# A change to a kernel

A Trainium2 kernel in raw Bass. Each change is traced through the code before it is run; then its result is given, and at the end why.

## The inputs

From the reference program:

~~~python
D_MODEL = 1024
BATCH = 1
SEQ = 256
DEPTH = 1
DEC_BATCH = 8
DEC_SEQ = 8
PAST_LEN = 2048
PAGE_SIZE = 128
D_MIX = D_MODEL
D_CONV = D_MIX // 2
D_HGRN = D_MIX - D_CONV
CONV_WIDTH = 3
CONV_GROUPS = 8
HGRN_EXPAND = 128
HGRN_HEADS = D_HGRN // HGRN_EXPAND
DK = HGRN_EXPAND
DV = D_HGRN // HGRN_HEADS
CHUNK = 64
N_EXPERTS = 32
TOP_K = 4
D_FF = D_MODEL
SWIGLU_LIMIT = 7.0
SWIGLU_ALPHA = 1.702
EPS = 1e-6
D_PROJ = 3 * D_CONV + 4 * D_HGRN
kernel_name = "hybrid_shortconv_hgrn2_moe_step"
_drawn_inputs = setup_inputs
def setup_inputs(seed: int = 0) -> dict:
    key = jax.random.key(seed)
    ks = jax.random.split(key, 24)
    nrm = lambda k, s, sc: jax.random.normal(k, s, jnp.float32) * sc
    return {
        "x_prompt": nrm(ks[0], (BATCH, SEQ, D_MODEL), 1.0),
        "x_sample": nrm(ks[1], (DEC_BATCH, DEC_SEQ, D_MODEL), 1.0),
        "state_conv": nrm(ks[2], (DEPTH, DEC_BATCH, CONV_WIDTH - 1, D_CONV), 1.0),
        "state_hgrn": nrm(ks[3], (DEPTH, DEC_BATCH, HGRN_HEADS, DK, DV), 0.3),
        "lb_logits": nrm(ks[4], (DEPTH + 1, D_HGRN), 0.5),
        "norm_mix_w": 1.0 + nrm(ks[5], (DEPTH, D_MODEL), 0.02),
        "w_in": nrm(ks[6], (DEPTH, D_MODEL, D_PROJ), D_MODEL ** -0.5),
        "conv_w": nrm(ks[7], (DEPTH, CONV_WIDTH, D_CONV), CONV_WIDTH ** -0.5),
        "conv_b": nrm(ks[8], (DEPTH, D_CONV), 0.01),
        "gnorm_w": 1.0 + nrm(ks[9], (DEPTH, D_HGRN), 0.02),
        "w_out": nrm(ks[10], (DEPTH, D_MIX, D_MODEL), D_MIX ** -0.5),
        "norm_ffn_w": 1.0 + nrm(ks[11], (DEPTH, D_MODEL), 0.02),
        "router_w": nrm(ks[12], (DEPTH, D_MODEL, N_EXPERTS), D_MODEL ** -0.5),
        "router_b": nrm(ks[13], (DEPTH, N_EXPERTS), 0.01),
        "w_gate": nrm(ks[14], (DEPTH, N_EXPERTS, D_MODEL, D_FF), D_MODEL ** -0.5),
        "b_gate": nrm(ks[15], (DEPTH, N_EXPERTS, D_FF), 0.01),
        "w_up": nrm(ks[16], (DEPTH, N_EXPERTS, D_MODEL, D_FF), D_MODEL ** -0.5),
        "b_up": nrm(ks[17], (DEPTH, N_EXPERTS, D_FF), 0.01),
        "w_down": nrm(ks[18], (DEPTH, N_EXPERTS, D_FF, D_MODEL), D_FF ** -0.5),
        "b_down": nrm(ks[19], (DEPTH, N_EXPERTS, D_MODEL), 0.01),
        "final_norm_w": 1.0 + nrm(ks[20], (D_MODEL,), 0.02),
    }
def setup_inputs(seed=0):
    import zlib
    import numpy as np
    out = dict(_drawn_inputs(seed))
    spreads = {}
    factors = {'b_gate': 8.0, 'b_up': 22.028, 'b_down': 8.0, 'final_norm_w': 8.622}
    for name, (base, spread) in spreads.items():
        noise = np.random.default_rng([zlib.crc32(name.encode()), seed]).standard_normal(out[name].shape)
        drawn = base * np.exp(spread * noise) if base else spread * noise
        out[name] = __import__('jax').numpy.asarray(drawn.astype(out[name].dtype))
    for name, factor in factors.items():
        out[name] = (out[name] * factor).astype(out[name].dtype)
    return out
~~~

## The kernel

This version passes the check below. Parts that the changes do not touch are left out, as marked.

~~~python
import concourse.bass as bass
from concourse import mybir
from contextlib import ExitStack
def hybrid_shortconv_hgrn2_moe_step(nc, A):
    f32, bf16, u8 = mybir.dt.float32, mybir.dt.bfloat16, mybir.dt.uint8
    i32, u32 = mybir.dt.int32, mybir.dt.uint32
    ALU, ACT, AX = mybir.AluOpType, mybir.ActivationFunctionType, mybir.AxisListType
    D = 1024
    KT = D // 128
    NP, NSEQ, LS = 256, 8, 8
    NT = NP + NSEQ * LS
    TOK = [(0, 128), (128, 128), (256, 64)]
    NH = 4
    E = 32
    SLOTS = 64
    ROUNDS = NT // SLOTS
    TOPK = 4
    LIMIT, ALPHA, EPS = 7.0, 1.702, 1e-6
    NLEV = 7
    NR = 16
    W_CHUNK = {"f": (0, 8), "q": (2, 6), "i": (4, 10), "g": (6, 12), "cg": (10, 2), "vc": (12, 4), "bg": (14, 0)}
    L_S0, L_BIAS, L_WOUT, L_EXP = 8, 16, 18, 22
    LPE = 12
    PER_BODY = 4
    BODIES = E // PER_BODY
    NO_RING_SEM = {0, 1, 8, 9}
    def ring_value(L):
        special = (L_S0, L_S0 + 1, L_BIAS, L_BIAS + 1)
        return 16 * sum(1 for q in range(L % NR, L + 1, NR) if q not in special)
    UNITS = ([("f", h) for h in range(NH)] + [("q", h) for h in range(NH)]
             + [("i", c, b) for c in range(2) for b in range(3)] + [("g", h) for h in range(NH)]
             + [("cg", c) for c in range(NH)] + [("vc", c) for c in range(NH)] + [("bg", c) for c in range(NH)])
    UIDX = {u: n for n, u in enumerate(UNITS)}
    STEPS = ([("lev", l, p) for l in range(NLEV + 1) for p in range(2)] + [("cross",)] + [("o", h) for h in range(NH)]
             + [("ss", h) for h in range(NH)] + [("ktok",), ("stp",)] + [("sts", h) for h in range(NH)])
    SCHED = []
# ... lines 37 to 43 left out
    LGB = [5, 0, 1]
    def load_done(L):
        for kind, (l0, _) in W_CHUNK.items():
            if l0 <= L < l0 + 2:
                return 1 + (UIDX[(kind, L - l0, 2)] if kind == "i" else UIDX[(kind, 2 * (L - l0) + 1)])
    ctx = ExitStack()
    with ctx:
        def sb(name, shape, dt=f32):
            return ctx.enter_context(nc.sbuf_tensor(name, shape, dt))
        def sem(name):
            return ctx.enter_context(nc.semaphore(name))
# ... lines 55 to 60 left out
        def view(region, at, pattern=None, **kw):
            n = 1
            for v in kw.pop("shape"):
                n *= v
            ap = region[:, at:at + n]
            return ap.rearrange(pattern, **kw) if pattern else ap
        hT = view(R1, 0, "p (k t) -> p k t", shape=(8, NT), k=8)
        qP = view(R1, 2560, "p (h t) -> p h t", shape=(4, NT), h=4)
        kS = view(R1, 3840, "p (h t) -> p h t", shape=(4, NT), h=4)
        vSel = [view(R1, at, "p (b d) -> p b d", shape=(8, 128), b=8) for at in (2560, 3584)]
        h2p = R1[:, 0:4608].bitcast(bf16).rearrange("p (s b d) -> p s b d", s=3, b=3)
# ... lines 72 to 83 left out
        h2f = view(R3, 0, "p (b d) -> p b d", shape=(2, D), b=2)
# ... lines 85 to 88 left out
        ga, gs, gu, gt, xgs, xgT, hidT, ysb, hid = [view(R3, 512 * n, shape=(512,)) for n in range(9)]
# ... lines 90 to 93 left out
        G = view(R4, 1536, "p (b s) -> p b s", shape=(3, 128), b=3)
        oh = view(R4, 1536, "p (b k e) -> p b k e", shape=(3, TOPK, E), b=3, k=TOPK)
        GT = view(R4, 1920, "p (n t) -> p n t", shape=(2, NT), n=2)
# ... lines 97 to 102 left out
        levMask = sb("levMask", [128, NLEV, 128], u8)
# ... lines 104 to 114 left out
        st = sb("st", [128, 24])
# ... lines 116 to 121 left out
        comb = sb("comb", [128, 3, E + 1])
# ... lines 123 to 126 left out
        P = sb("P", [128, 3, SLOTS], bf16)
        eh = sb("eh", [128, 2, SLOTS], bf16)
        ps = ctx.enter_context(nc.psum_tensor("ps", [128, 8, 512], f32))
        def banks(a, n, rows, cols):
            return ps[0:rows, a:a + n, 0:cols]
        ringIn = [sem(f"ring_in{s}") for s in range(NR)]
# ... lines 133 to 145 left out
        ssq2Done, root2Done, x2TOut, exDone, partDone = (sem("ssq2"), sem("root2"), sem("x2T_out"), sem("ex_done"),
                                                          sem("part_done"))
        sigDone, xgOut, gtOut, hidTOut, yEvac = sem("sig_done"), sem("xg_out"), sem("gt_out"), sem("hidT_out"), sem("y_evac")
        finSq, finRoot = sem("fin_sq"), sem("fin_root")
        step = sem("dve_step")
        parOut, scaleDone, hTOut, levOut, kScaled = sem("par_out"), sem("scale_done"), sem("hT_out"), sem("lev_out"), sem("k_scaled")
        f8Out, mixDone, stPOut, stSOut = sem("f8_out"), sem("mix_done"), sem("stp_out"), sem("sts_out")
        x2Done, resid, lgOut, mxDone, selDone, posOut = (sem("x2_done"), sem("resid"), sem("lg_out"), sem("mx_done"),
                                                         sem("sel_done"), sem("pos_out"))
        h2Parts, roundsDone, histOut, epsOut, maskOut = sem("h2_parts"), sem("rounds_done"), sem("hist_out"), sem("eps_out"), sem("mask_out")
        prep, prepG, aDone, uDone, tDone, hidDone, xgTOut, accDone = (sem("prep"), sem("prep_gates"), sem("a_done"), sem("u_done"), sem("t_done"),
                                                               sem("hid_done"), sem("xgT_out"), sem("acc_done"))
        posShift, zeroed, moeDone, finDone = sem("pos_shift"), sem("zeroed"), sem("moe_done"), sem("fin_done")
        lastMM = sem("last_mm")
        aloneP, aloneV, aloneT = sem("alone_pool"), sem("alone_dve"), sem("alone_pe")
        warm = sem("warm")
        vSelDone, s0Scaled, tailIn, biasDone, biasPart, biasRest, ehDone = (sem("vsel_done"), sem("s0_scaled"), sem("tail_in"),
                                                                  sem("bias_done"), sem("bias_part"), sem("bias_rest"), sem("eh_done"))
        w_in = A["w_in"][0].rearrange("(k p) n -> p k n", p=128)
        w_out = A["w_out"][0].rearrange("(k p) n -> p k n", p=128)
        w_exp = [A[n][0].rearrange("e (k p) n -> e p k n", p=128) for n in ("w_gate", "w_up", "w_down")]
        b_exp = [A[n][0] for n in ("b_gate", "b_up", "b_down")]
        s0 = ring[:, L_S0:L_S0 + 2, :].rearrange("p s (n d) -> p (s n) d", d=128)
        s0v = s0.rearrange("p (b h) d -> p b h d", h=NH)
        biasRaw = ring[:, L_BIAS % NR:L_BIAS % NR + 2, :].rearrange("p s n -> p (s n)")
        def slot_k(L, cols):
            return ring[:, L % NR, :].rearrange("p (k n) -> p k n", n=cols)
        START = 1
        def credit(eng, *sems):
            for s in sems:
                eng.sem_inc(s, START)
        def further_rounds(eng, one_round):
            rounds = eng.value_load(roundsT[0:1, :], min_val=1, max_val=ROUNDS)
            with eng.If(rounds > 1):
                with eng.Fori(1, ROUNDS) as r:
                    with eng.If(rounds > r):
                        one_round(r)
                        eng.nop()
                    with eng.Else():
                        eng.nop()
                eng.nop()
            with eng.Else():
                eng.nop()
        block = ctx.enter_context(nc.Block())
        @block.sync
        def _(sp):
            def load_expert(e, j, s):
                m, c = divmod(j, 4)
                sp.dma_start(ring[:, s, :].rearrange("p (k n) -> p k n", n=D),
                             w_exp[m][e, :, 2 * c:2 * c + 2, :]).then_inc(ringIn[s], 16)
            def load_in(L, col):
                sp.dma_start(slot_k(L, 256), w_in[:, :, 256 * col:256 * col + 256]).then_inc(ringIn[L % NR], 16)
            for b, (t0, n) in enumerate(TOK):
                src = A["x_prompt"][0, t0:t0 + n, :] if b < 2 else A["x_sample"].rearrange("s t d -> (s t) d")
                sp.dma_start(x[0:n, b, :], src).then_inc(xIn[b], 16)
            sp.dma_start(consts[:], A["consts"]).then_inc(constIn, 16)
            for kind in ("f", "q", "i", "g"):
# ... lines 203 to 215 left out
            for n in range(LPE * PER_BODY):
                L = L_EXP + n
# ... lines 218 to 229 left out
            def body(first, it):
                for n in range(LPE * PER_BODY):
                    sp.wait_ge(wUsed, (first + (n - NR + 1)) + it * (LPE * PER_BODY) + START)
                    load_expert(it * PER_BODY + n // LPE, n % LPE, (L_EXP + n) % NR)
# ... lines 234 to 236 left out
            def all_loads(r):
                with sp.Fori(0, BODIES) as it:
                    body(r * (LPE * E), it)
            further_rounds(sp, all_loads)
            yp = A["y_prompt"][0].rearrange("(b p) d -> b p d", p=128)
            for b, (t0, n) in enumerate(TOK):
                sp.wait_ge(finDone, b + 1)
                dst = yp[b] if b < 2 else A["y_sample"].rearrange("s t d -> (s t) d")
                sp.dma_start(dst, yout[0:n, b, :]).then_inc(yOut, 16)
# ... lines 246 to 250 left out
        def _(pool):
# ... lines 252 to 254 left out
            for h in range(NH):
# ... lines 256 to 262 left out
                pool.tensor_tensor(vSel[h % 2][0:64], v[0:64, 2, 128 * h:128 * h + 128].unsqueeze(1).broadcast_to([64, 8, 128]),
                                   seqMask[0:64, :].unsqueeze(2).broadcast_to([64, 8, 128]), ALU.mult).then_inc(vSelDone, 1)
                pool.tensor_tensor(s0v[:, :, h, :], s0v[:, :, h, :], f8[:, h, :].unsqueeze(2).broadcast_to([128, 8, 128]),
                                   ALU.mult).then_inc(s0Scaled, 1)
            pool.wait_ge(stSOut, NH)
            pool.dma_start(A["new_hgrn_sample"][0].rearrange("b h k v -> k (b h) v"), s0).then_inc(s0Out, 16)
            for n in range(2):
                pool.wait_ge(unitOut[n], len(UNITS) // 2)
            pool.tensor_copy(tail[:, :, 0:2], u[:, :, NP:NP + 2])
            pool.tensor_copy(tail[:, :, 2:18].rearrange("p c (s w) -> p c s w", w=2),
                             u[:, :, NP + 2:].rearrange("p c (s w) -> p c s w", w=10)[:, :, :, 8:10]).then_inc(tailIn, 1)
            pool.wait_ge(woutMM, 3)
            pool.dma_start(fnw, A["final_norm_w"].partition_broadcast(128)).then_inc(fnwIn, 16)
            hf2 = h2f[0:64, 0, :]
            pool.wait_ge(partDone, 5)
            pool.wait_ge(resid, 5)
            pool.tensor_tensor(hf2, hf2, h2p[0:64, 0, 2, :], ALU.subtract).then_inc(resid, 1)
            pool.wait_ge(partDone, 6)
            pool.wait_ge(resid, 6)
            pool.tensor_tensor(h2p[0:64, 2, 2, :], hf2, h2p[0:64, 1, 2, :], ALU.subtract).then_inc(h2Parts, 1)
            def pick(value, par):
                pool.sem_inc(aloneP, 1)
                pool.tensor_copy(eh[:, par, :], expCol[:, value].broadcast_to([128, SLOTS])).then_inc(ehDone, 1)
            pool.wait_ge(tailIn, 1)
            def one_round(r):
                pool.wait_ge(ehDone, r * (E + 1) + START)
                pool.wait_ge(wUsed, r * (LPE * E) + START)
                pick(slice(0, 1), 0)
                with pool.Fori(0, BODIES) as it:
                    for j in range(PER_BODY):
                        pool.wait_ge(wUsed, r * (LPE * E) + (it * (LPE * PER_BODY) + LPE * j) + START)
                        pick(bass.ds(it * PER_BODY + (j + 1), 1), (j + 1) % 2)
# ... lines 295 to 298 left out
        def _(act):
# ... lines 300 to 303 left out
            act.wait_ge(epsOut, 1)
            act.activation(st[:, 22:23], epsT[:], ACT.Sqrt).then_inc(warm, 1)
            for b, (t0, n) in enumerate(TOK):
                act.wait_ge(xIn[b], 16)
                if b:
                    act.wait_ge(ssqDone, b)
                act.activation(junk[0:n], x[0:n, b, :], ACT.Square, accum_out=st[0:n, b:b + 1]).then_inc(ssqDone, 1)
                act.wait_ge(ssqDone, b + 1)
                act.activation(st[0:n, 3 + b:4 + b], st[0:n, b:b + 1], ACT.Sqrt, bias=epsT[0:n, :], scale=1.0 / D)\
# ... lines 313 to 315 left out
            for item in SCHED:
# ... lines 317 to 322 left out
                if kind == "f":
                    h = item[1]
                    act.activation(fdec[:, h, :], src, ACT.Sigmoid)
                    act.activation(kS[:, h, :], src, ACT.Sigmoid, scale=-1.0).then_inc(out, 1)
                elif kind == "q":
                    act.activation(q[:, item[1], :], src, ACT.Copy).then_inc(out, 1)
                elif kind == "i":
                    _, c, b = item
# ... lines 331 to 374 left out
            def root2(b):
                t0, n = TOK[b]
                act.wait_ge(x2Done, b + 1)
                if b == 2:
                    act.wait_ge(h2Parts, 1)
                act.activation(h2f[0:n, b % 2, :], x[0:n, b, :], ACT.Square, accum_out=st[0:n, 9 + b:10 + b]).then_inc(ssq2Done, 1)
                act.wait_ge(ssq2Done, b + 1)
                act.activation(st[0:n, 12 + b:13 + b], st[0:n, 9 + b:10 + b], ACT.Sqrt, bias=epsT[0:n, :], scale=1.0 / D)\
                   .then_inc(root2Done, 1)
            def part(b, p):
                n = TOK[b][1]
                act.wait_ge(resid, 2 * b + p + 1)
                act.activation(h2p[0:n, p, b, :], h2f[0:n, b % 2, :], ACT.Copy).then_inc(partDone, 1)
            def exps(b):
                act.wait_ge(mxDone, b + 1)
                act.activation(ex[:, b, :], lg[:, b, 0:4], ACT.Exp).then_inc(exDone, 1)
            def bring_table(func, n):
                act.wait_ge(warm, n)
                act.activation(st[:, 22:23], epsT[:], func).then_inc(warm, 1)
            bring_table(ACT.Sqrt, 1)
            root2(0)
# ... lines 396 to 409 left out
            def one_round(r):
                p0, e0 = r * (E + 1), r * E
                def prefetch(m, scattered, par):
                    act.wait_ge(xgMM, m + 1 + START)
                    act.wait_ge(xgTMM, m + START)
                    act.activation(xgs, ps[:, 3, :], ACT.Copy).then_inc(xgOut, 1)
                    act.wait_ge(gtMM, m + 1 + START)
                    act.wait_ge(scatMM, scattered + START)
                    act.activation(GT[:, par, :], ps[:, 5, 0:NT], ACT.Copy).then_inc(gtOut, 1)
                prefetch(p0, e0 * 3, 0)
                with act.Fori(0, BODIES) as it:
                    for j in range(PER_BODY):
                        e = e0 + (it * PER_BODY + j)
                        m = p0 + (it * PER_BODY + (j + 1))
                        act.wait_ge(aDone, e + 1 + START)
                        act.wait_ge(hidDone, e + START)
                        act.activation(gs, ga, ACT.Sigmoid, scale=ALPHA).then_inc(sigDone, 1)
                        prefetch(m, e * 3 + 3, (j + 1) % 2)
                        act.wait_ge(hidTMM, e + 1 + START)
                        act.wait_ge(wUsed, e * LPE + START)
                        act.activation(hidT, ps[:, 4, :], ACT.Copy).then_inc(hidTOut, 1)
                        act.wait_ge(wUsed, e * LPE + LPE + START)
                        act.wait_ge(scatMM, e * 3 + 3 + START)
                        act.activation(ysb, ps[:, 2, :], ACT.Copy).then_inc(yEvac, 1)
            one_round(0)
            act.wait_ge(roundsDone, 1)
# ... lines 436 to 446 left out
        def _(dve):
            count = {}
            def did(ins, s=step):
                ins.then_inc(s, 1)
                count[s.name] = count.get(s.name, 0) + 1
                return s, count[s.name]
            def need(*done):
                for s, n in done:
                    dve.wait_ge(s, n)
            credit(dve, posShift, prep, prepG, aDone, uDone, tDone, hidDone, xgTOut, accDone)
            TT, TS, STT = dve.tensor_tensor, dve.tensor_scalar, dve.scalar_tensor_tensor
# ... lines 458 to 472 left out
            LB, CW, CB, GN, NM, NF = 0, 8, 20, 24, 28, 36
# ... lines 474 to 495 left out
            for item in SCHED:
# ... lines 497 to 509 left out
                elif kind == "vc":
# ... lines 511 to 516 left out
                    TT(us[:, :, 2:10], src[:, NP:NT].rearrange("p (s w) -> p s w", w=8),
                       cv[:, c, NP:NT].rearrange("p (s w) -> p s w", w=8), ALU.mult).then_inc(unitOut[n % 2], 1)
                elif kind == "bg":
                    c = item[1]
# ... lines 521 to 532 left out
                    need(done)
                    TT(mixT[:, c, :], src[:, 0:NT], cv[:, c, :], ALU.mult).then_inc(unitOut[n % 2], 1)
                elif kind == "lev":
                    _, l, p = item
# ... lines 537 to 547 left out
                        for m in mq:
                            dve.wait_ge(unitOut[m % 2], m // 2 + 1)
                        fp[p] = did(TT(pairs(qP, p), pairs(q, p), pairs(fdec, p), ALU.mult), levOut)
                    else:
                        size = 1 << (l - 1)
                        for hh in range(2):
                            m_ = levMask[:, l - 1, :].unsqueeze(1).broadcast_to([128, 2, 128])
                            last = did(dve.copy_predicated(outT[:, hh], m_, tiles[:, hh]))
                        if l <= 3:
                            m_ = levMask[0:64, l - 1, 0:64].unsqueeze(1).broadcast_to([64, 2, 64])
                            last = did(dve.copy_predicated(outS, m_, smp))
                        need(last, fp[p])
                        cols = NT if size <= 4 else NP
                        blk = lambda ap: pairs(ap, p)[:, :, 0:cols].rearrange("p h (b two t) -> p h b two t", two=2, t=size)
                        nb = cols // (2 * size)
                        fv, qv, kv = blk(fdec), blk(qP), blk(kS)
                        shape = [128, 2, nb, size]
# ... lines 565 to 587 left out
            b3 = bias3.rearrange("p m d -> p (m d)")
            TT(biasRaw[64:128, 0:3 * D], biasRaw[64:128, 0:3 * D], b3[64:128], ALU.subtract).then_inc(biasRest, 1)
            dve.wait_ge(biasPart, 2)
            dve.wait_ge(biasRest, 1)
            TT(biasRaw[96:128, 0:3 * D], biasRaw[96:128, 0:3 * D], b3[96:128], ALU.subtract).then_inc(biasRest, 1)
            WB = [0, 2, 4]
            def add_mixer(b):
                t0, n = TOK[b]
                dve.wait_ge(woutMM, b + 1)
                if b < 2:
                    TT(x[0:n, b, :], x[0:n, b, :], ps[0:n, WB[b]:WB[b] + 2, :].rearrange("p a n -> p (a n)"), ALU.add)\
                        .then_inc(x2Done, 1)
                else:
                    did(TT(x[0:n, b, 0:512], x[0:n, b, 0:512], ps[0:n, WB[b], :], ALU.add))
                    TT(x[0:n, b, 512:1024], x[0:n, b, 512:1024], ps[64:64 + n, WB[b], :], ALU.add).then_inc(x2Done, 1)
            def norm_rows(b):
                t0, n = TOK[b]
                dve.wait_ge(x2TMM, b + 1)
                if b:
                    dve.wait_ge(lgMM, b)
                dve.tensor_copy(x2T[:, :, 0:n], ps[:, 6:8, :].rearrange("p a (k t) -> p (a k) t", t=128)[:, :, 0:n])\
                    .then_inc(x2TOut, 1)
                dve.wait_ge(root2Done, b + 1)
                need(did(dve.reciprocal(st[0:n, 15 + b:16 + b], st[0:n, 12 + b:13 + b])))
                dve.wait_ge(x2Done, b + 1)
                TS(h2f[0:n, b % 2, :], x[0:n, b, :], st[0:n, 15 + b:16 + b], None, ALU.mult).then_inc(resid, 1)
            def remainders(b):
                n, hf = TOK[b][1], h2f[0:TOK[b][1], b % 2, :]
                dve.wait_ge(partDone, 2 * b + 1)
                TT(hf, hf, h2p[0:n, 0, b, :], ALU.subtract).then_inc(resid, 1)
                dve.wait_ge(partDone, 2 * b + 2)
                dve.wait_ge(resid, 2 * b + 2)
                did(TT(h2p[0:n, 2, b, :], hf, h2p[0:n, 1, b, :], ALU.subtract), h2Parts)
            def choose(b):
                n = TOK[b][1]
                four = [128, TOPK, E]
                dve.wait_ge(lgMM, b + 1)
                need(did(STT(lg[0:n, b, :], ps[0:n, LGB[b], E * b:E * b + E], st[0:n, 15 + b:16 + b], rb[0:n, :], ALU.mult, ALU.add)))
                need(did(dve.max(mx[0:n, b, :], lg[0:n, b, :])))
                need(did(dve.max_index(mi[0:n, b, :], mx[0:n, b, :], lg[0:n, b, :])))
                did(TS(lg[0:n, b, 0:4], mx[0:n, b, 0:4], mx[0:n, b, 0:1], None, ALU.subtract), mxDone)
                need(did(dve.tensor_copy(mif[0:n, b, :], mi[0:n, b, :])))
                need(did(TT(oh[:, b], expId.unsqueeze(1).broadcast_to(four), mif[:, b, 0:4].unsqueeze(2).broadcast_to(four),
                            ALU.is_equal)))
                dve.tensor_reduce(sel[0:n, b, :], oh[0:n, b].rearrange("p k e -> p e k"), AX.X, ALU.max).then_inc(selDone, 1)
            def weigh(b0, b1):
                nb = b1 - b0
                dve.wait_ge(exDone, b1)
                e_, s_, o_ = ex[:, b0:b1, :], st[:, 18 + b0:18 + b1], oh[:, b0:b1]
                need(did(dve.tensor_reduce(s_, e_, AX.X, ALU.add)))
                need(did(dve.reciprocal(s_, s_)))
                need(did(TT(e_, e_, s_.unsqueeze(2).broadcast_to([128, nb, 4]), ALU.mult)))
                need(did(TT(o_, o_, e_.unsqueeze(3).broadcast_to([128, nb, TOPK, E]), ALU.mult)))
                did(dve.tensor_reduce(comb[:, b0:b1, 0:E], o_.rearrange("p b k e -> p b e k"), AX.X, ALU.add))
            add_mixer(0)
            norm_rows(0)
            remainders(0)
            add_mixer(1)
            choose(0)
            norm_rows(1)
            remainders(1)
            weigh(0, 1)
            add_mixer(2)
            norm_rows(2)
            choose(1)
            choose(2)
            did(dve.memset(GT[:, 1, :], 0.0))
            did(dve.memset(ysb, 0.0), zeroed)
            weigh(1, 3)
            for b, (t0, n) in enumerate(TOK):
                dve.wait_ge(posMM, 3)
                dve.wait_ge(selDone, b + 1)
                did(STT(posm[0:n, b, 0:E], ps[0:n, 5, 128 + E * b:128 + E * b + E], 1.0, sel[0:n, b, :], ALU.add, ALU.mult), posOut)
            dve.wait_ge(posOut, 3)
            dve.wait_ge(stOut, 16)
            dve.wait_ge(tailOut, 32)
            def count_rounds():
                need(did(dve.tensor_reduce(cmax[0:1, :], ps[0:1, 5, 256:256 + E], AX.X, ALU.max)))
                need(did(TS(st[0:1, 0:8], roundStart[0:1, :], cmax[0:1, 0:1], None, ALU.is_lt)))
                need(did(dve.tensor_reduce(cmax[0:1, :], st[0:1, 0:8], AX.X, ALU.add)))
                did(dve.tensor_copy(roundsT[0:1, :], cmax[0:1, :]), roundsDone)
            def one_round(r):
                p0, e0 = r * (E + 1), r * E
                def prepare(m, col):
                    dve.wait_ge(xgMM, m + START)
                    for b, (t0, n) in enumerate(TOK):
                        ins = TS(P[0:n, b, :], iota2[0:n, 0:SLOTS], posm[0:n, b, col], None, ALU.is_equal)
                    ins.then_inc(prep, 1)
                    dve.wait_ge(gtMM, m + START)
                    for b, (t0, n) in enumerate(TOK):
                        ins = TS(G[0:n, b, :], iota2[0:n, :], posm[0:n, b, col], comb[0:n, b, col], ALU.is_equal, ALU.mult)
                    ins.then_inc(prepG, 1)
                def gathered(m):
                    dve.wait_ge(xgTMM, m + 1 + START)
                    TT(xgT.rearrange("p (c a s) -> p c a s", c=4, a=2),
                       ps[:, 3, :].rearrange("p (c a s) -> p c a s", c=4, a=2),
                       par[:, NF:NF + 8].rearrange("p (a c) -> p c a", a=2).unsqueeze(3).broadcast_to([128, 4, 2, SLOTS]),
                       ALU.mult).then_inc(xgTOut, 1)
                def add_rows(e):
                    for b, (t0, n) in enumerate(TOK):
                        dve.wait_ge(scatMM, e * 3 + (b + 1) + START)
                        dve.wait_ge(accDone, e * 3 + b + START)
                        TT(x[0:n, b, :], x[0:n, b, :], ps[0:n, 6:8, :].rearrange("p a n -> p (a n)"), ALU.add)\
                            .then_inc(accDone, 1)
                dve.wait_ge(posShift, r + START)
                prepare(p0, slice(0, 1))
                if isinstance(r, int):
                    count_rounds()
                gathered(p0)
                with dve.Fori(0, BODIES) as it:
                    for j in range(PER_BODY):
                        e = e0 + (it * PER_BODY + j)
                        m = p0 + (it * PER_BODY + (j + 1))
                        prepare(m, bass.ds(it * PER_BODY + (j + 1), 1))
                        add_rows(e)
                        dve.wait_ge(wUsed, e * LPE + 4 + START)
                        TS(ga, ps[:, 0, :], LIMIT, None, ALU.min).then_inc(aDone, 1)
                        dve.wait_ge(wUsed, e * LPE + 8 + START)
                        TS(gu, ps[:, 1, :], LIMIT, -LIMIT, ALU.min, ALU.max).then_inc(uDone, 1)
                        dve.wait_ge(aDone, e + 1 + START)
                        dve.wait_ge(uDone, e + 1 + START)
                        STT(gt, gu, 1.0, ga, ALU.add, ALU.mult).then_inc(tDone, 1)
                        dve.wait_ge(sigDone, e + 1 + START)
                        dve.wait_ge(tDone, e + 1 + START)
                        dve.wait_ge(hidTMM, e + START)
                        TT(hid, gt, gs, ALU.mult).then_inc(hidDone, 1)
                        gathered(m)
                dve.wait_ge(prep, p0 + (E + 1) + START)
                dve.sem_inc(aloneV, 1)
                TS(posm[:], posm[:], -float(SLOTS), None, ALU.add).then_inc(posShift, 1)
                dve.wait_ge(accDone, (e0 + E) * 3 + START)
                dve.wait_ge(xgTOut, (r + 1) * (E + 1) + START)
                dve.sem_inc(aloneV, 1)
# ... lines 721 to 724 left out
            def final_scale(b):
                n = TOK[b][1]
                dve.wait_ge(finRoot, b + 1)
                need(did(dve.reciprocal(st[0:n, 6 + b:7 + b], st[0:n, 3 + b:4 + b])))
                STT(yout[0:n, b, :], x[0:n, b, :], st[0:n, 6 + b:7 + b], fnw[0:n], ALU.mult, ALU.mult).then_inc(finDone, 1)
            for b, (t0, n) in enumerate(TOK):
                dve.wait_ge(lastMM, b + 1)
                TT(x[0:n, b, :], x[0:n, b, :], ps[0:n, 2 * b:2 * b + 2, :].rearrange("p a n -> p (a n)"), ALU.add).then_inc(moeDone, 1)
                if b:
                    final_scale(b - 1)
            dve.wait_ge(moeDone, 3)
            final_scale(2)
        @block.tensor
        def _(pe):
            MM, TR = pe.matmul, pe.transpose
# ... lines 740 to 755 left out
            for item in SCHED:
                kind = item[0]
                if item in UIDX:
# ... lines 759 to 762 left out
                    if kind == "i":
                        _, c, b = item
                        t0, nt = TOK[b]
                        L = l0 + c
# ... lines 767 to 777 left out
                elif kind == "lev":
# ... lines 779 to 782 left out
                                m = UIDX[(kk, h)]
                                pe.wait_ge(unitOut[m % 2], m // 2 + 1)
                        pe.wait_ge(kScaled, 2 * p + 2)
                    else:
                        pe.wait_ge(levOut, 2 * (l - 1) + p + 1)
                    src = q if l == 0 else qP
                    for hh in range(2):
                        h = 2 * p + hh
                        for b in range(2):
                            ins = MM(ps[:, 2 + h, 128 * b:128 * b + 128], kS[:, h, 128 * b:128 * b + 128],
                                     src[:, h, 128 * b:128 * b + 128], start=True, stop=True)
                        if l <= 3:
                            ins = MM(ps[0:64, 2 + h, NP:NT], kS[:, h, NP:NT], src[:, h, NP:NT], start=True, stop=True)
                    ins.then_inc(levMM, 1)
                elif kind == "cross":
                    pe.wait_ge(levOut, 2 * (NLEV + 1))
                    for h in range(NH):
                        ins = MM(ps[:, 6, 128 * h:128 * h + 128], kS[:, h, 0:128], qP[:, h, 128:256], start=True, stop=True)
                    ins.then_inc(levMM, 1)
# ... lines 802 to 816 left out
                elif kind == "ss":
                    h = item[1]
                    pe.wait_ge(oSq, h + 1)
                    if h >= 2:
                        pe.wait_ge(oRoot, h - 1)
                    MM(ps[:, 6 + h % 2, 0:NT], ones, sc[:, h, 0:NT], start=True, stop=True).then_inc(ssMM, 1)
                elif kind == "ktok":
                    pe.wait_ge(oRoot, NH)
# ... lines 825 to 850 left out
            def tails():
                pe.wait_ge(tailIn, 1)
                for c in range(4):
                    ins = TR(ps[0:18, 7, 128 * c:128 * c + 128], tail[:, c, :], ident)
                ins.then_inc(tailMM, 1)
            def wout(b, k_tiles):
                t0, n = TOK[b]
                for k in k_tiles:
                    L = L_WOUT + k // 2
                    w = slot_k(L, D)[:, k % 2, :]
                    if b == 0 and k % 2 == 0:
                        pe.wait_ge(ringIn[L % NR], ring_value(L))
                    for half in range(2):
                        dst = ps[0:n, 2 * b + half, :] if b < 2 else ps[64 * half:64 * half + 64, 4, :]
                        ins = MM(dst, mixT[:, k, t0:t0 + n], w[:, 512 * half:512 * half + 512], start=(k == 0), stop=(k == KT - 1))
                if k == KT - 1:
                    ins.then_inc(woutMM, 1)
            def turn_x2(b):
                t0, n = TOK[b]
                pe.wait_ge(x2Done, b + 1)
                if b:
                    pe.wait_ge(x2TOut, b)
                else:
                    pe.wait_ge(tailTOut, 1)
                for k in range(KT):
                    ins = TR(ps[:, 6 + k // 4, 128 * (k % 4):128 * (k % 4) + n], x[0:n, b, 128 * k:128 * k + 128], ident[0:n, 0:n])
                ins.then_inc(x2TMM, 1)
            def logits(b):
                t0, n = TOK[b]
                pe.wait_ge(x2TOut, b + 1)
                for k in range(KT):
                    ins = MM(ps[0:n, LGB[b], E * b:E * b + E], x2T[:, k, 0:n], rw[:, k, :], start=(k == 0), stop=(k == KT - 1))
                ins.then_inc(lgMM, 1)
            def positions(b):
                t0, n = TOK[b]
                pe.wait_ge(selDone, b + 1)
                for a in range(b):
                    MM(ps[0:n, 5, 128 + E * b:128 + E * b + E], onesb[:, 0:n], sel[:, a, :], start=(a == 0), stop=False)
                ins = MM(ps[0:n, 5, 128 + E * b:128 + E * b + E], trib[0:n, 0:n], sel[0:n, b, :], start=(b == 0), stop=True)
                if b == 2:
                    for a, (_, na) in enumerate(TOK):
                        ins = MM(ps[:, 5, 256:256 + E], onesb[0:na, :], sel[0:na, a, :], start=(a == 0), stop=(a == 2))
                ins.then_inc(posMM, 1)
            pe.wait_ge(mixDone, NH)
            pe.wait_ge(unitOut[0], len(UNITS) // 2)
            pe.wait_ge(unitOut[1], len(UNITS) // 2)
            wout(0, range(KT))
            tails()
# ... lines 899 to 906 left out
            wout(2, range(KT // 2, KT))
            logits(1)
            turn_x2(2)
            logits(2)
            for b in range(3):
                positions(b)
            pe.wait_ge(h2Parts, 2)
            pe.wait_ge(biasDone, 1)
            pe.wait_ge(zeroed, 1)
            def one_round(r):
                p0, e0 = r * (E + 1), r * E
                def gather(m):
                    pe.wait_ge(prep, m + 1 + START)
                    pe.wait_ge(xgTOut, m + START)
                    for b, (t0, n) in enumerate(TOK):
                        if b == 2:
                            pe.wait_ge(h2Parts, 3)
                        for part in range(3):
                            for half in range(2):
                                ins = MM(ps[64 * half:64 * half + 64, 3, :], P[0:n, b, :],
                                         h2p[0:n, part, b, 512 * half:512 * half + 512],
                                         start=(b == 0 and part == 0), stop=(b == 2 and part == 2))
                    ins.then_inc(xgMM, 1)
                def turn_gates(m):
                    pe.wait_ge(roundsDone, 1)
                    pe.wait_ge(prepG, m + 1 + START)
                    pe.wait_ge(gtOut, m + START)
                    for b, (t0, n) in enumerate(TOK):
                        ins = TR(ps[:, 5, t0:t0 + n], G[0:n, b, :], ident[0:n, 0:n])
                    ins.then_inc(gtMM, 1)
                def turn(m):
                    pe.wait_ge(xgOut, m + 1 + START)
                    for c in range(4):
                        ins = TR(ps[:, 3, 128 * c:128 * c + 128], xgs[:, 128 * c:128 * c + 128], ident)
                    ins.then_inc(xgTMM, 1)
                def scatter(b, e, par):
                    t0, n = TOK[b]
                    pe.wait_ge(accDone, e * 3 + b + START)
                    if n == 64:
                        pe.sem_inc(aloneT, 1)
                    for half in range(2):
                        ins = MM(ps[0:n, 6 + half, :], GT[64 * half:64 * half + 64, par, t0:t0 + n],
                                 ysb[64 * half:64 * half + 64, :], start=True, stop=True)
                    ins.then_inc(scatMM, 1)
# ... lines 951 to 965 left out
                            if k // 2 < len(between):
                                between[k // 2]()
                half_c = lambda ap: (lambda k: ap[:, 128 * (k % 4) + 64 * (k // 4):128 * (k % 4) + 64 * (k // 4) + 64])
                gather(p0)
                turn_gates(p0)
                turn(p0)
                with pe.Fori(0, BODIES) as it:
                    for j in range(PER_BODY):
                        e = e0 + (it * PER_BODY + j)
                        m0 = p0 + (it * PER_BODY + j)
                        m = p0 + (it * PER_BODY + (j + 1))
                        def scatter_before(b, e=e, m0=m0, j=j):
                            if b == 0:
                                pe.wait_ge(yEvac, e + START)
                                pe.wait_ge(gtOut, m0 + START)
                            scatter(b, e, (j + 1) % 2)
# ... lines 982 to 1011 left out
_IN = ["x_prompt", "x_sample", "state_conv", "state_hgrn", "w_in", "w_out", "router_w", "router_b", "w_gate", "b_gate",
       "w_up", "b_up", "w_down", "b_down", "final_norm_w"]
_ROWS = ["lb_logits", "conv_w", "conv_b", "gnorm_w", "norm_mix_w", "norm_ffn_w"]
_OUT = [("y_prompt", (1, 256, 1024)), ("y_sample", (8, 8, 1024)), ("new_conv_prompt", (1, 1, 2, 512)),
        ("new_hgrn_prompt", (1, 1, 4, 128, 128)), ("new_conv_sample", (1, 8, 2, 512)),
        ("new_hgrn_sample", (1, 8, 4, 128, 128))]
def _constants():
    import numpy as np
    p = np.arange(128)
    slots = np.tile(np.arange(1, 65), 2)
    pick = (p[:, None] % 32 == np.arange(34)[None]) & (p[:, None] // 32 != 1)
    parts = [np.eye(128), p[:, None] < p[None], np.ones((128, 128)), np.broadcast_to(slots, (128, 128)), pick,
             np.broadcast_to(64 * np.arange(8), (128, 8)), p[:, None] // 8 == np.arange(8)[None],
             np.broadcast_to(np.arange(32), (128, 32))]
    consts = np.ascontiguousarray(np.concatenate([a.astype(np.float32) for a in parts], axis=1))
    s, t = p[:, None], p[None]
    lev = [(s // (2 * n) == t // (2 * n)) & (s // n % 2 == 0) & (t // n % 2 == 1) for n in (1, 2, 4, 8, 16, 32, 64)]
    return consts, np.ascontiguousarray(np.stack(lev, axis=1).astype(np.float32))
def kernel(**inputs):
# ... lines 1031 to 1037 left out
    aps = {n: nc.dram_tensor("in_" + n, a.shape, mybir.dt.from_np(a.dtype), kind="ExternalInput").ap()
           for n, a in arrays.items()}
    for n, shape in _OUT:
        aps[n] = nc.dram_tensor(n, shape, mybir.dt.float32, kind="ExternalOutput").ap()
# ... lines 1042 to 1045 left out
~~~

## The check

Each version is built for the chip and then run in the instruction-level simulator with its race detector on. The run must end, and the outputs must be finite and agree with the reference within bounds. A version can fail by a data race, a semaphore race, a deadlock, NaN or inf, wrong values, a read of memory that it has not written, or a refusal by the build. The simulator fills memory that was never written with NaN and refuses most reads of bytes that still belong to an earlier tile.

## Change 1, to the kernel above

~~~diff
--- before.py
+++ after.py
@@ -170,6 +170,10 @@
         biasRaw = ring[:, L_BIAS % NR:L_BIAS % NR + 2, :].rearrange("p s n -> p (s n)")
         def slot_k(L, cols):
             return ring[:, L % NR, :].rearrange("p (k n) -> p k n", n=cols)
+        def later_blocks(ap, l):
+            lead = " ".join("abc"[:len(ap.shape) - 1])
+            v = ap.rearrange(f"{lead} (n two t) -> {lead} n two t", two=2, t=1 << (l - 1))
+            return v[:, :, 1, :] if len(ap.shape) == 2 else v[:, :, :, 1, :]
         START = 1
         def credit(eng, *sems):
             for s in sems:
@@ -273,13 +277,15 @@
                              u[:, :, NP + 2:].rearrange("p c (s w) -> p c s w", w=10)[:, :, :, 8:10]).then_inc(tailIn, 1)
             pool.wait_ge(woutMM, 3)
             pool.dma_start(fnw, A["final_norm_w"].partition_broadcast(128)).then_inc(fnwIn, 16)
-            hf2 = h2f[0:64, 0, :]
-            pool.wait_ge(partDone, 5)
-            pool.wait_ge(resid, 5)
-            pool.tensor_tensor(hf2, hf2, h2p[0:64, 0, 2, :], ALU.subtract).then_inc(resid, 1)
-            pool.wait_ge(partDone, 6)
-            pool.wait_ge(resid, 6)
-            pool.tensor_tensor(h2p[0:64, 2, 2, :], hf2, h2p[0:64, 1, 2, :], ALU.subtract).then_inc(h2Parts, 1)
+            for b in (1, 2):
+                n = TOK[b][1]
+                hf = h2f[0:n, b % 2, :]
+                pool.wait_ge(partDone, 2 * b + 1)
+                pool.wait_ge(resid, 2 * b + 1)
+                pool.tensor_tensor(hf, hf, h2p[0:n, 0, b, :], ALU.subtract).then_inc(resid, 1)
+                pool.wait_ge(partDone, 2 * b + 2)
+                pool.wait_ge(resid, 2 * b + 2)
+                pool.tensor_tensor(h2p[0:n, 2, b, :], hf, h2p[0:n, 1, b, :], ALU.subtract).then_inc(h2Parts, 1)
             def pick(value, par):
                 pool.sem_inc(aloneP, 1)
                 pool.tensor_copy(eh[:, par, :], expCol[:, value].broadcast_to([128, SLOTS])).then_inc(ehDone, 1)
@@ -551,11 +557,13 @@
                     else:
                         size = 1 << (l - 1)
                         for hh in range(2):
-                            m_ = levMask[:, l - 1, :].unsqueeze(1).broadcast_to([128, 2, 128])
-                            last = did(dve.copy_predicated(outT[:, hh], m_, tiles[:, hh]))
+                            m_ = later_blocks(levMask[:, l - 1, :], l)
+                            m_ = m_.unsqueeze(1).broadcast_to([128, 2] + list(m_.shape[1:]))
+                            last = did(dve.copy_predicated(later_blocks(outT[:, hh], l), m_, later_blocks(tiles[:, hh], l)))
                         if l <= 3:
-                            m_ = levMask[0:64, l - 1, 0:64].unsqueeze(1).broadcast_to([64, 2, 64])
-                            last = did(dve.copy_predicated(outS, m_, smp))
+                            m_ = later_blocks(levMask[0:64, l - 1, 0:64], l)
+                            m_ = m_.unsqueeze(1).broadcast_to([64, 2] + list(m_.shape[1:]))
+                            last = did(dve.copy_predicated(later_blocks(outS, l), m_, later_blocks(smp, l)))
                         need(last, fp[p])
                         cols = NT if size <= 4 else NP
                         blk = lambda ap: pairs(ap, p)[:, :, 0:cols].rearrange("p h (b two t) -> p h b two t", two=2, t=size)
@@ -644,16 +652,12 @@
             remainders(0)
             add_mixer(1)
             choose(0)
+            weigh(0, 1)
             norm_rows(1)
-            remainders(1)
-            weigh(0, 1)
             add_mixer(2)
             norm_rows(2)
             choose(1)
             choose(2)
-            did(dve.memset(GT[:, 1, :], 0.0))
-            did(dve.memset(ysb, 0.0), zeroed)
-            weigh(1, 3)
             for b, (t0, n) in enumerate(TOK):
                 dve.wait_ge(posMM, 3)
                 dve.wait_ge(selDone, b + 1)
@@ -673,6 +677,8 @@
                     for b, (t0, n) in enumerate(TOK):
                         ins = TS(P[0:n, b, :], iota2[0:n, 0:SLOTS], posm[0:n, b, col], None, ALU.is_equal)
                     ins.then_inc(prep, 1)
+                    if isinstance(r, int) and isinstance(m, int):
+                        weigh(1, 3)
                     dve.wait_ge(gtMM, m + START)
                     for b, (t0, n) in enumerate(TOK):
                         ins = TS(G[0:n, b, :], iota2[0:n, :], posm[0:n, b, col], comb[0:n, b, col], ALU.is_equal, ALU.mult)
@@ -693,6 +699,8 @@
                 prepare(p0, slice(0, 1))
                 if isinstance(r, int):
                     count_rounds()
+                    dve.memset(GT[:, 1, :], 0.0)
+                    dve.memset(ysb, 0.0).then_inc(zeroed, 1)
                 gathered(p0)
                 with dve.Fori(0, BODIES) as it:
                     for j in range(PER_BODY):
@@ -786,13 +794,14 @@
                     else:
                         pe.wait_ge(levOut, 2 * (l - 1) + p + 1)
                     src = q if l == 0 else qP
+                    cols = (lambda ap: ap) if l == 0 else lambda ap: later_blocks(ap, l)
                     for hh in range(2):
                         h = 2 * p + hh
                         for b in range(2):
-                            ins = MM(ps[:, 2 + h, 128 * b:128 * b + 128], kS[:, h, 128 * b:128 * b + 128],
-                                     src[:, h, 128 * b:128 * b + 128], start=True, stop=True)
+                            ins = MM(cols(ps[:, 2 + h, 128 * b:128 * b + 128]), kS[:, h, 128 * b:128 * b + 128],
+                                     cols(src[:, h, 128 * b:128 * b + 128]), start=True, stop=True)
                         if l <= 3:
-                            ins = MM(ps[0:64, 2 + h, NP:NT], kS[:, h, NP:NT], src[:, h, NP:NT], start=True, stop=True)
+                            ins = MM(cols(ps[0:64, 2 + h, NP:NT]), kS[:, h, NP:NT], cols(src[:, h, NP:NT]), start=True, stop=True)
                     ins.then_inc(levMM, 1)
                 elif kind == "cross":
                     pe.wait_ge(levOut, 2 * (NLEV + 1))
@@ -910,17 +919,16 @@
             logits(2)
             for b in range(3):
                 positions(b)
-            pe.wait_ge(h2Parts, 2)
+            pe.wait_ge(h2Parts, 1)
             pe.wait_ge(biasDone, 1)
-            pe.wait_ge(zeroed, 1)
             def one_round(r):
                 p0, e0 = r * (E + 1), r * E
                 def gather(m):
                     pe.wait_ge(prep, m + 1 + START)
                     pe.wait_ge(xgTOut, m + START)
                     for b, (t0, n) in enumerate(TOK):
-                        if b == 2:
-                            pe.wait_ge(h2Parts, 3)
+                        if b:
+                            pe.wait_ge(h2Parts, b + 1)
                         for part in range(3):
                             for half in range(2):
                                 ins = MM(ps[64 * half:64 * half + 64, 3, :], P[0:n, b, :],
@@ -969,6 +977,7 @@
                 gather(p0)
                 turn_gates(p0)
                 turn(p0)
+                pe.wait_ge(zeroed, 1)
                 with pe.Fori(0, BODIES) as it:
                     for j in range(PER_BODY):
                         e = e0 + (it * PER_BODY + j)
~~~

### Trace

1. The diff, in order.
- `later_blocks(ap, l)`: new helper that keeps the later half of each pair of blocks of size `1 << (l-1)`.
- Pool: remainders for b=1 and b=2; `h2f`, `h2p`, semaphores `partDone`, `resid`, `h2Parts`.
- DVE `lev`: `copy_predicated` on later blocks of `outT`, `outS`, `tiles`, `smp`, `levMask`.
- DVE order: `weigh(0, 1)` goes before `norm_rows(1)`; `remainders(1)`, both memsets and `weigh(1, 3)` leave this place.
- `prepare`: `weigh(1, 3)` enters between the P and G builds in round 0; `comb`, `oh`, `ex`, `st`.
- DVE `one_round`: memsets of `GT[:, 1, :]` and `ysb` after `count_rounds()`, incrementing `zeroed`.
- PE `lev`: later columns of PSUM banks 2+h and of `qP`.
- PE: `h2Parts` waits become 1, then b+1 inside `gather`; the `zeroed` wait moves after `turn(p0)`.

2. Level trimming. The mask is `(s // (2 * n) == t // (2 * n)) & (s // n % 2 == 0) & (t // n % 2 == 1)` with n = 1<<(l-1). For l=1, columns 1, 3, 5, ... can be nonzero; for l=4, columns 8-15, 24-31, ...; for l=7, columns 64-127. `v[:, :, 1, :]` keeps exactly those. Is a useful column lost? None: the dropped columns have mask 0 on every row. Every PSUM column copied is written by that level's matmul, because both sides use the same helper and the same l.

3. Shapes. `ps[:, 2 + h, a:b]` has two dims, so the output is [128, 128/(2t), t], 64 elements; the moving operand matches it and the stationary stays 128 columns. The copies have shape [128, 2, 128/(2t), t]: three free dims, like the `[128, 2, nb, size]` operands already used on DVE. For samples, l=1..3 gives [64, 2, 64/(2t), t]. `start=True` clears the bank's bits, but each matmul here is a single-shot overwrite with nothing left to accumulate. PSUM contiguity costs only speed. The `levOut`, `levMM` and `need(last, fp[p])` waits are unchanged.

4. Pool remainders. Values of `resid`: `norm_rows(0)` 1, `remainders(0)` 2, `norm_rows(1)` 3, Pool 4, `norm_rows(2)` 5, Pool 6. Can `norm_rows(2)` supply the fourth increment? DVE no longer waits for b=1's parts itself. It does wait `root2Done` 3, so the matter rests on whether ScalarE issues `root2(2)` after `part(1, 1)`, which itself waits `resid` 4. The ScalarE sequence after `root2(0)` is left out, so this stays undecided. `weigh(0, 1)` before `norm_rows(1)` likewise needs `exps(0)` ahead of the `part(1, *)` calls, in the same omitted lines.

5. `h2Parts` and reuse of `h2f`. DVE gives 1, Pool gives 2 and 3. `gather` waits 1 before b=0, 2 before b=1 and 3 before b=2, each matching the write of `h2p[0:n, 2, b, :]`. `h2f` covers R3 0-2047, the same floats as `ga, gs, gu, gt`. Does DVE overwrite `gu`/`gt` while Pool still works on `h2f[:, 1]`? `TS(gu, ...)` waits `wUsed` 8+START, from PE expert work behind `gather(p0)`, which passed `h2Parts` 3. The alias is ordered. Pool's operands are all in SBUF, so they are legal.

6. `zeroed`. Who could write or read `ysb` or `GT[:, 1]` before the memsets? PE enters its body only after `zeroed`, and the first scatter with par 1 is there. ScalarE writes `GT` par 1 only in the body, after `xgMM` for m=1 and `aDone` for e=0; its first prefetch uses par 0. `ysb` is written after `wUsed` LPE+START. One increment on the second memset serves both on the in-order DVE queue. Before `zeroed`, PE does `gather`, `turn_gates` (needing `roundsDone`) and `turn`; DVE reaches the memsets without needing anything behind that wait, so no cycle appears.

7. `weigh(1, 3)` inside `prepare`. In round 0, r=0 and p0=0 are ints, so `prepare(0, slice(0, 1))` runs it once; the loop calls have a register m. The `prep` increment precedes it. It waits `exDone` 3. It reads and rescales `oh[:, 1:3]`, R4 floats 1664-1919, which G also occupies; the G writes come afterwards on the same queue, so `oh` is not overwritten before `weigh` has been issued.

8. Its result. Last line: `did(dve.tensor_reduce(comb[:, b0:b1, 0:E], ..., AX.X, ALU.add))`, with no `need` around it. Formerly the three `posm` instructions followed and `dve.wait_ge(posOut, 3)` stood before `one_round`; being later on the same queue, their completion covered the `comb` write. That cover now lies before `weigh(1, 3)`.

9. What stands between the reduce and its reader now? Only `dve.wait_ge(gtMM, m + START)`, with m=0: `gtMM` >= 1. START is the credit, and PE's first real `gtMM` increment comes from `turn_gates(0)`, which itself needs `prepG` from the very G build that follows. So that wait says nothing about `comb`. Next come G with b=0, reading `comb[:, 0, 0:1]` (the earlier `weigh(0, 1)`, covered by later `need`s), then b=1 reading `comb[0:128, 1, 0:1]` and b=2 reading `comb[0:64, 2, 0:1]`, both written by the uncovered reduce.

10. Does queue order close it? The Trainium skill on VectorE states that the drain does not make a same-engine read after write safe, and that a per-partition scalar operand may be read stale. It also measures that one intervening DVE op removes the staleness, and b=0's G sits in between, so the numbers may come out right. No semaphore orders the accesses, however, and this kernel guards such pairs elsewhere: `need(did(...))` in `choose`, and `accDone`, `aDone` and `uDone` waits by DVE on its own work. `weigh`'s own `need`s stop at the multiply before the reduce.

11. Weighing. Trimming, `zeroed`, `h2Parts` and the R3 reuse close. The `resid` order and the place of `exps(0)` depend on omitted lines. The printed lines give a write of `comb[:, 1:3]` and a scalar read of it with no wait, on every schedule, in the first `prepare`. The forecast is a reported data race.

Verdict before the run: it fails with a data race (chance of passing: 7 in 100).

### Result

The version failed with a data race.

~~~text
RaceCondition: Single-core race (core 0)
READ(comb) without proper synchronization with prior op WRITE(comb) which is DVE instruction #229, but this READ is only synchronized with DVE instructions through #228.
Prior Instruction I-2138 : DVE TensorReduce wait:S[dve_step]>=150 out=[dt.float32@comb_set+33:[[99, 128], [33, 2], [1, 32]]] in=[dt.float32@R4_set+1664:[[2632, 128], [128, 2], [1, 32], [32, 4]]] op=AluOpType.add axis=AxisListType.X  update:S[dve_step]++1
Current Instruction I-2141 : DVE TensorScalarPtr out=[dt.float32@R4_set+1664:[[2632, 128], [1, 128]]] in=[dt.float32@consts_set+384:[[594, 128], [1, 128]], dt.float32@posm_set+33:[[99, 128], [1, 1]], dt.float32@comb_set+33:[[99, 128], [1, 1]]] op0=AluOpType.is_equal reverse0=False op1=AluOpType.mult reverse1=False apply_transpose=False is_tensor_scalar_addr=False is_scalar_tensor_tensor=False is_tensor_tensor_scan=False negate_second_output=False 
~~~

## Trying a fix

Steps 8 and 9 found it: prior I-2138 is `weigh(1, 3)`'s unwaited last reduce (DVE #229), writing `comb` from offset 33; current I-2141 is the b=1 G build, reading scalar `comb+33`, synchronized only through #228. The reduce needs its own wait inside `weigh`.

~~~diff
--- before.py
+++ after.py
@@ -647,5 +647,5 @@
                 need(did(TT(e_, e_, s_.unsqueeze(2).broadcast_to([128, nb, 4]), ALU.mult)))
                 need(did(TT(o_, o_, e_.unsqueeze(3).broadcast_to([128, nb, TOPK, E]), ALU.mult)))
-                did(dve.tensor_reduce(comb[:, b0:b1, 0:E], o_.rearrange("p b k e -> p b e k"), AX.X, ALU.add))
+                need(did(dve.tensor_reduce(comb[:, b0:b1, 0:E], o_.rearrange("p b k e -> p b e k"), AX.X, ALU.add)))
             add_mixer(0)
             norm_rows(0)
~~~

The wait on `step` after the reduce orders both `comb` rows before the G builds, and the reduce's read of `oh` before G overwrites it. It adds no increment, so no count moves, and it waits only on earlier DVE work, so no cycle arises. The old `remainders(1)` stood before `add_mixer(2)`, which forces `part(1, 1)` before `root2(2)`, so the `resid` order holds. A second fault could still hide in PE's or Pool's later phases, in the body or in omitted lines. Chance of passing: 87 in 100.

The patched version passed the check.

The pass confirms that waiting on `weigh`'s last reduce removes the reported race, and shows no second fault; the patched version was not run on a chip. The patch cures the fault and keeps every part of the change. The same wait now also follows `weigh(0, 1)`, where later `need`s already covered the reduce. A wait right after the `weigh(1, 3)` call in `prepare` would have been narrower.

## Why change 1 failed

The Trainium skill's VectorE page gives the rule: queue order does not make a same-engine read after write safe. Before the change, the three `posm` instructions and `dve.wait_ge(posOut, 3)` stood between the reduce and the G builds. Chip harm is unclear: the skill measured stale scalar operands, but also that one intervening DVE op removes them, and G for b=0 intervenes.

The trace in hindsight. Steps 8 and 9 decided it, and they hold.

Step 4 stayed open because ScalarE's order after `root2(0)` is left out. The patched version passed with `weigh(0, 1)` right after `choose(0)`, so that place does not deadlock. The `resid` order follows from printed lines: before the change, `remainders(1)` waited `partDone` 4 ahead of `add_mixer(2)`, while `root2(2)` waits `x2Done` 3. ScalarE therefore had to issue `part(1, 1)` before `root2(2)`, and the diff changes no ScalarE line. As `part(1, 1)` waits `resid` 4 and `norm_rows(2)` waits `root2Done` 3, the fourth `resid` increment is Pool's.

Step 5's account of `wUsed` leans on PE lines left out.

To carry over. When a block of DVE work is moved closer to its reader, check whether its last write was covered only by a wait that stood between the two, and whether any wait that remains counts that write, or later work on the same in-order queue, rather than only a credit.
